# A change to a kernel

A Trainium2 kernel in Tile. Each change is traced through the code before it is run; then its result is given, and at the end why.

## The inputs

From the reference program:

~~~python
D_MODEL = 2048
BATCH = 1
SEQ = 512
DEPTH = 1
DEC_BATCH = 8
DEC_SEQ = 4
PAST_LEN = 4096
PAGE_SIZE = 128
M_HEADS = 4
M_WIDTH = D_MODEL
M_HEAD_DIM = M_WIDTH // M_HEADS
M_CHUNK = 64
A_HEADS = 32
A_HEAD_DIM = 64
A_KV_HEADS = 4
A_GROUP = A_HEADS // A_KV_HEADS
A_WIDTH = A_HEADS * A_HEAD_DIM
A_KV_WIDTH = A_KV_HEADS * A_HEAD_DIM
WINDOW = 128
DN_ALPHA = (2.0 * DEPTH) ** 0.25
DN_BETA = (8.0 * DEPTH) ** -0.25
LN_EPS = 1e-5
SPLITS = (M_WIDTH, M_WIDTH, M_WIDTH, M_WIDTH, M_WIDTH,
          A_WIDTH, A_KV_WIDTH, A_KV_WIDTH, A_WIDTH,
          D_MODEL, D_MODEL,
          M_HEADS, M_HEADS)
SPLIT_SCALES = (1.0, 1.0, DN_BETA, 1.0, 1.0,
                1.0, 1.0, DN_BETA, 1.0,
                1.0, 1.0,
                1.0, 1.0)
IN_COLS = sum(SPLITS)
kernel_name = 'hybrid_mlstm_swa_decode_step'
_drawn_inputs = setup_inputs
def setup_inputs(seed: int = 0) -> dict:
    key = jax.random.key(seed)
    ks = jax.random.split(key, 18)
    f32 = jnp.float32
    wb = min(WINDOW, PAST_LEN)
    col_scale = jnp.concatenate([jnp.full((w,), s, f32) for w, s in zip(SPLITS, SPLIT_SCALES)])
    return {
        'x_prompt': jax.random.normal(ks[0], (BATCH, SEQ, D_MODEL), f32),
        'x_sample': jax.random.normal(ks[1], (DEC_BATCH, DEC_SEQ, D_MODEL), f32),
        'state_mlstm_C': jax.random.normal(ks[2], (DEC_BATCH, M_HEADS, M_HEAD_DIM, M_HEAD_DIM), f32),
        'state_mlstm_n': jax.random.normal(ks[3], (DEC_BATCH, M_HEADS, M_HEAD_DIM), f32),
        'state_mlstm_m': 0.5 * jax.random.normal(ks[4], (DEC_BATCH, M_HEADS), f32),
        'state_attn_k': jax.random.normal(ks[5], (DEC_BATCH, wb, A_KV_HEADS, A_HEAD_DIM), f32),
        'state_attn_v': 0.6 * jax.random.normal(ks[6], (DEC_BATCH, wb, A_KV_HEADS, A_HEAD_DIM), f32),
        'w_in': jax.random.normal(ks[7], (D_MODEL, IN_COLS), f32) * (D_MODEL ** -0.5) * col_scale,
        'b_igate': 0.1 * jax.random.normal(ks[8], (M_HEADS,), f32),
        'b_fgate': jnp.linspace(3.0, 6.0, M_HEADS, dtype=f32) + 0.1 * jax.random.normal(ks[9], (M_HEADS,), f32),
        'mlstm_norm_w': 1.0 + 0.1 * jax.random.normal(ks[10], (M_WIDTH,), f32),
        'attn_sinks': 0.5 * jax.random.normal(ks[11], (A_HEADS,), f32),
        'w_proj_m': jax.random.normal(ks[12], (M_WIDTH, D_MODEL), f32) * (M_WIDTH ** -0.5) * DN_BETA,
        'w_proj_a': jax.random.normal(ks[13], (A_WIDTH, D_MODEL), f32) * (A_WIDTH ** -0.5) * DN_BETA,
        'w_out': jax.random.normal(ks[14], (D_MODEL, D_MODEL), f32) * (D_MODEL ** -0.5) * DN_BETA,
        'ln_w': 1.0 + 0.1 * jax.random.normal(ks[15], (D_MODEL,), f32),
        'ln_b': 0.1 * jax.random.normal(ks[16], (D_MODEL,), f32),
    }
def setup_inputs(seed=0):
    import zlib
    import numpy as np
    out = dict(_drawn_inputs(seed))
    spreads = {}
    factors = {'mlstm_norm_w': 8.0, 'attn_sinks': 8.0, 'w_proj_a': 3.275}
    for name, (base, spread) in spreads.items():
        noise = np.random.default_rng([zlib.crc32(name.encode()), seed]).standard_normal(out[name].shape)
        drawn = base * np.exp(spread * noise) if base else spread * noise
        out[name] = __import__('jax').numpy.asarray(drawn.astype(out[name].dtype))
    for name, factor in factors.items():
        out[name] = (out[name] * factor).astype(out[name].dtype)
    return out
~~~

## The kernel

This version passes the check below. Parts that the changes do not touch are left out, as marked.

~~~python
# ... lines 1 to 4 stand in the diff
F32 = mybir.dt.float32
F32R = mybir.dt.float32r
AF = mybir.ActivationFunctionType
ALU = mybir.AluOpType
D = 2048
SEQ = 512
NB = 8
NTS = 4
NS = NB * NTS
T = SEQ + NS
HT = T // 2
# ... lines 16 to 22 left out
QM, KM, VM, OM, ZM, QA, KA, VA_, ZA, GM, GA, GI = (
# ... lines 24 to 30 left out
def constants():
# ... lines 32 to 46 left out
    same = (own[:, None] // 4 == tt[None, :] // 4) & (own[:, None] <= tt[None, :])
# ... lines 48 to 52 left out
    for at, low in ((C_R + 10, part >= 2), (C_R + 12, part % 2 == 1)):
        c[:, at], c[:, at + 1] = low, np.where(low, -1.0, 1.0)
    c[:, C_Q:C_Q + 128] = np.where(tok[:, None] == tok[None, :], 0.25, 0.0)
    return c
def build(tc, nc, i, o, dbg=None):
    es = ExitStack()
    with es:
        _build(tc, nc, i, o, es)
def _build(tc, nc, i, o, es):
    PSUM = bass.MemoryType.PSUM
    ALL = slice(0, 128)
    def pool(stack, name, bufs, space=None, side=None):
        kw = {"space": space} if space is not None else {}
        if space is None:
            kw["side"] = side or "right"
            kw["reuse_waits"] = "tile"
        return stack.enter_context(tc.tile_pool(name=name, bufs=bufs, **kw))
    y_p, y_s, C_p, n_p, m_p, kb_p, vb_p, C_s, n_s, m_s, kb_s, vb_s = o
    V, A, G, PE = nc.vector, nc.scalar, nc.gpsimd, nc.tensor
    cst = pool(es, "cst", 1, side="left")
    esL = es.enter_context(ExitStack())
    act = pool(esL, "act", 8, side="left")
    wr = pool(es, "wr", 3)
    wp = pool(es, "wp", 2)
    evp = pool(es, "ev", 3)
    psB = pool(es, "psB", 4, PSUM)
# ... lines 79 to 93 stand in the diff
        count[0] += 1
        return f"{s}_{count[0]}"
    def sm():
        return psB.tile([128, 512], F32, tag="sm", name=nm("sm"))
    def ev(n=T):
        return evp.tile([128, n], F32, tag="ev", name=nm("ev"))
    def r32(ap):
        return ap.bitcast(F32)
    def two(ap):
        return ap.rearrange("p (a b) -> p a b", a=2)
    def blk(ap, n=4):
        return ap.rearrange("p (b x) -> p b x", b=n)
    live = []
    def spawn(g):
        live.append(g)
    state = {}
    def tick():
        for g in list(live):
            if next(g, StopIteration) is StopIteration:
                live.remove(g)
    def drain():
        while live:
            tick()
# ... lines 117 to 120 left out
    bi = cst.tile([4, 2], F32, name="bi")
# ... lines 122 to 139 left out
    d_vr = dr.tile([T, 256], F32, name="d_vr")
    d_ks = dr.tile([NS, 256], F32, name="d_ks")
# ... lines 142 to 149 left out
    d_n3 = dr.tile([8, 128, HT], F32, name="d_n3")
    d_s4 = dr.tile([8, 128, HT], F32, name="d_s4")
    def kview(name):
        return i[name].rearrange("(kt p) c -> p kt c", p=128)
    win = kview("w_in")
    def load_half(wv, c0, half):
        raw = wr.tile([128, 8, 128], F32, tag="raw", name=nm("raw"))
        state["load"] = nc.sync.dma_start(raw[:], wv[:, half * 8:half * 8 + 8, c0:c0 + 128])
        return raw
    def split(raw, p=None, tags=("wh", "wl")):
        p = p or wp
        wh = p.tile([128, 8, 128], F32R, tag=tags[0], name=nm("wh"))
        wl = p.tile([128, 8, 128], F32R, tag=tags[1], name=nm("wl"))
        state["wh"] = A.copy(wh[:], raw[:])
        state["wl"] = V.tensor_tensor(out=wl[:], in0=raw[:], in1=r32(wh[:]), op=ALU.subtract)
        return wh, wl
    @contextmanager
    def behind(*what):
        with ExitStack() as st:
# ... lines 169 to 174 stand in the diff
            for n, (a, b) in enumerate(((wh, xh), (wh, xl), (wl, xh))):
                for f, c, w in cols:
                    PE.matmul(ps[ALL, f, 0:w], a[:, kk], b(k, c, w),
                              start=(k == 0 and n == 0), stop=(k == 15 and n == 2))
            if (k + 1) % every == 0:
                tick()
# ... lines 181 to 192 stand in the diff
            raw = raws[half] or load_half(wv, c0, half)
            if prio:
                with tc.high_priority(offset=prio):
                    wh, wl = split(raw)
            else:
                wh, wl = split(raw)
            products(ps, half, wh, wl, xh, xl, cols, every)
        return ps
    def pv(ps, r=ALL):
        return ps[r, :, :272]
    def psamp(ps, r=ALL):
        return ps[r, 1, 240:272]
    def hilo(src, hi, lo, eng=None):
        A.copy(hi, src)
        (eng or V).tensor_tensor(out=lo, in0=src, in1=r32(hi), op=ALU.subtract)
    def act_tiles(p, s):
        return [p.tile([128, 4, T], F32R, tag="act", name=nm(s)) for _ in range(4)]
    def whole(tiles):
        return lambda k, c, w: tiles[k // 4][:, k % 4, c:c + w]
    def quad(p, s):
        return [p.tile([128, 8, HT], F32R, tag="act", name=nm(s + n)) for n in "hl"]
    a11, a21 = quad(act, "a11"), quad(act, "a21")
    xk2 = [[act.tile([128, 4, T], F32R, tag="act", name=nm("xk2")) for _ in range(2)] for _ in range(2)]
    def xview(p):
        def of(k, c, w):
            if k < 8:
                return (a11, a21)[c // HT][p][:, k, c % HT:c % HT + w]
            return xk2[p][k // 4 - 2][:, k % 4, c:c + w]
        return of
    xh, xl = xview(0), xview(1)
    esX = ExitStack()
    act2 = pool(esX, "act2", 6, side="left")
    s1, n2, n3 = quad(act2, "s1"), quad(act2, "n2"), quad(act2, "n3")
    esQ = ExitStack()
    wr2 = pool(esQ, "wr2", 3)
    pe_ = pool(esQ, "pe", 1)
    esG = ExitStack()
    t544 = pool(esG, "t544", 12)
    tx = pool(esG, "tx", 4)
    def t5(dt=F32, n=T):
        return t544.tile([128, n], dt, tag="t544", name=nm("t"))
    pxs = sm()
    raw0 = []
    xs_src = i["x_sample"].rearrange("b t d -> (b t) d")
    warm = sm()
    for _ in range(24):
        PE.transpose(warm[:, 0:128], ident, ident)
    for g in range(4):
        xt = []
        for t in range(4):
            x_ = t5(n=512)
            nc.sync.dma_start(x_[:], i["x_prompt"][0, t * 128:t * 128 + 128, g * 512:g * 512 + 512])
            xt.append(x_)
        xs = ev(512)
        nc.sync.dma_start(xs[:NS], xs_src[:, g * 512:g * 512 + 512])
        if g < 3:
            raw0.append(load_half(win, VA_ + 128 * (g // 2), g % 2))
        for q in range(4):
            pt = sm()
# ... lines 252 to 255 left out
            if g < 2:
                hilo(pt[:, 0:HT], a11[0][:, k], a11[1][:, k])
                hilo(pt[:, HT:SEQ], a21[0][:, k, 0:SEQ - HT], a21[1][:, k, 0:SEQ - HT])
            else:
                hilo(pt[:], xk2[0][g - 2][:, q, 0:SEQ], xk2[1][g - 2][:, q, 0:SEQ])
        k4 = slice(g * 4, g * 4 + 4)
        sdst = [a21[p][:, k4, SEQ - HT:HT] if g < 2 else xk2[p][g - 2][:, :, SEQ:T] for p in range(2)]
        hilo(blk(pxs[:, g * 128:g * 128 + 128]), *sdst)
    nc.sync.dma_start(cc[:, 128:C_Q], i["consts"][:, 128:C_Q])
    nc.sync.dma_start(bi[:, 0:1], i["b_igate"].unsqueeze(1))
    nc.sync.dma_start(bi[:, 1:2], i["b_fgate"].unsqueeze(1))
# ... lines 267 to 269 left out
    nc.sync.dma_start(sinkc[:], i["attn_sinks"].unsqueeze(1).to_broadcast([AH, NTS]))
# ... lines 271 to 273 left out
    A.copy(m8r[:], cc[:, C_R:C_R + 8])
    def gates_half(ps, half):
        raw = wr.tile([128, 8, 128], F32, tag="raw", name=nm("graw"))
        nc.sync.dma_start(raw[:, :, 0:8], win[:, half * 8:half * 8 + 8, GI:GI + 8])
        wa = wp.tile([128, 8, 128], F32R, tag="wh", name=nm("wga"))
        wb = wp.tile([128, 8, 128], F32R, tag="wl", name=nm("wgb"))
        G.memset(r32(wa[:]), 0.0)
        G.memset(r32(wb[:]), 0.0)
        for g in range(2):
            src = raw[:, :, g * 4:g * 4 + 4]
            hi = wa[:, :, g * 32:g * 32 + 4]
            A.copy(hi, src)
            A.copy(wb[:, :, g * 32:g * 32 + 4], src)
            V.tensor_tensor(out=wa[:, :, 64 + g * 32:68 + g * 32], in0=src, in1=r32(hi), op=ALU.subtract)
        for kk in range(8):
# ... lines 289 to 295 stand in the diff
            return t5(n=n)[:4]
        def b48(ap):
            return ap.rearrange("p (b t) -> p b t", t=NTS)
# ... lines 299 to 310 stand in the diff
        yield
        dd, s, s2, p, lf = row(), u, u2, row(), row()
        V.tensor_scalar(dd, e_, 2.0, None, op0=ALU.add)
        V.reciprocal(dd, dd)
        V.tensor_tensor(out=s, in0=e_, in1=dd, op=ALU.mult)
        V.tensor_tensor(out=s2, in0=s, in1=s, op=ALU.mult)
# ... lines 317 to 320 left out
        V.scalar_tensor_tensor(p, p, 1.0, s, op0=ALU.add, op1=ALU.mult)
        V.tensor_scalar(lf, fg, 0.0, None, op0=ALU.min)
# ... lines 323 to 327 left out
        G.memset(rst[:, SEQ:T:NTS], 0.0)
        V.tensor_tensor_scan(c, rst, lf, 0.0, ALU.mult, ALU.add)
        ap, d0 = lf, row()
        V.tensor_tensor(out=ap, in0=ig, in1=c, op=ALU.subtract)
        G.memset(d0, 0.0)
        V.tensor_copy(d0[:, 128:SEQ:128], c[:, 127:SEQ - 1:128])
        V.memset(d0[:, SEQ:T:NTS], NEG)
        am, M = p, fg
        V.tensor_copy(am, ap)
        V.tensor_tensor(out=am[:, SEQ:T:NTS], in0=ap[:, SEQ:T:NTS], in1=m0, op=ALU.max)
# ... lines 338 to 340 left out
        V.tensor_tensor(out=mrow, in0=c, in1=M, op=ALU.add)
        nc.sync.dma_start(m_p.rearrange("a h -> h a"), mrow[:, SEQ - 1:SEQ])
        nc.sync.dma_start(m_s.rearrange("b h -> h b"), mrow[:, SEQ + 3:T:NTS])
        T1, T2 = t5(), t5()
# ... lines 345 to 348 left out
        A1, A2, A3 = ig[:, 0:384], rst[:, 0:256], d0[:, 0:128]
        def bc128(r, n):
            return r.unsqueeze(2).to_broadcast([4, n, 128])
        V.tensor_tensor(out=blk(A1, 3), in0=blk(ap[:, 0:384], 3), in1=bc128(ce[:, 0:3], 3), op=ALU.add)
        V.tensor_tensor(out=blk(A2, 2), in0=blk(A1[:, 0:256], 2), in1=bc128(ce[:, 1:3], 2), op=ALU.add)
        V.tensor_tensor(out=blk(A3, 1), in0=blk(A2[:, 0:128], 1), in1=bc128(ce[:, 2:3], 1), op=ALU.add)
        wl_ = dd
        nML = nM[:, SEQ - 1:SEQ]
        for b, src in enumerate((A3, A2, A1, ap)):
            V.tensor_scalar(wl_[:, b * 128:b * 128 + 128], src[:, b * 128:b * 128 + 128], nML, None, op0=ALU.add)
        nMs = nM[:, SEQ + 3:T:NTS]
        V.tensor_tensor(out=b48(wl_[:, SEQ:T]), in0=b48(ap[:, SEQ:T]), in1=bc4(nMs), op=ALU.add)
        it, dc = am[:, 0:NS], am[:, NS:NS + NB]
        V.tensor_tensor(out=b48(it), in0=b48(nM[:, SEQ:T]), in1=bc4(m0), op=ALU.add)
        V.tensor_tensor(out=dc, in0=m0, in1=nMs, op=ALU.add)
# ... lines 364 to 366 left out
        A.activation(T2[32:36, SEQ:T], it, AF.Exp)
        A.activation(dc, dc, AF.Exp)
        V.tensor_copy(T1[0:4, :], ap)
        V.tensor_copy(T1[32:36, 0:384], A1)
        V.tensor_copy(T1[64:68, 0:256], A2)
        V.tensor_copy(T1[96:100, 0:128], A3)
        reps = []
        for src in (T2, T1, T2):
            rep = ev(128) if len(reps) < 2 else t5(n=128)
            if reps:
                V.tensor_copy(rep[:].rearrange("p (b r t) -> p b r t", b=NB, r=4),
                              src[:, SEQ:T].rearrange("p (b t) -> p b t", t=NTS).unsqueeze(2).to_broadcast([128, NB, 4, NTS]))
            else:
# ... lines 380 to 386 stand in the diff
            for b in range(4):
                PE.transpose(pt[:, b * 128:b * 128 + 128], src[:, b * 128:b * 128 + 128], ident)
            PE.transpose(pt2[:, 0:128], rep[:], ident)
            if src is T2:
                PE.transpose(pt2[:, 128:256], reps[2][:], ident)
                V.tensor_copy(colW[:, 0], pt2[:, 192:196])
                V.tensor_scalar(colW[:, 1], pt2[:, 192:196], cc[:, C_R + 10:C_R + 11], None, op0=ALU.mult)
            V.tensor_copy(dst[:, 0:4], pt[:].rearrange("p (b d x) -> p b d x", b=4, d=4)[:, :, 0:m, 0:4])
            V.tensor_copy(dst[:, 4], pt2[:, 0:128].rearrange("p (d x) -> p d x", d=4)[:, 0:m, 0:4])
        pd = sm()
# ... lines 397 to 400 left out
        pd2 = sm()
        PE.transpose(pd2[:8, 0:4], dc, ident[:4, :4])
        V.tensor_copy(dcc[:], pd2[:8, 0:4])
    def attn_values(kk, vt):
        yield
        yield
        pt, pt2 = sm(), sm()
        for b in range(4):
            PE.transpose(pt[:, b * 128:b * 128 + 128], vt[:, b * 128:b * 128 + 128], ident)
        PE.transpose(pt2[:32, 0:128], vt[:, SEQ:T], ident)
        cs = slice(kk * 128, kk * 128 + 128)
        vr, vs = ev(512), ev(128)
        A.copy(vr[:], pt[:])
        V.tensor_copy(vs[:32], pt2[:32, 0:128])
        nc.sync.dma_start(d_vr[0:SEQ, cs].rearrange("(b p) c -> p b c", p=128), blk(vr[:]))
        nc.sync.dma_start(d_vr[SEQ:T, cs], vs[:32])
        nc.sync.dma_start(vb_p[0].rearrange("t k d -> t (k d)")[:, cs], vr[:, 384:512])
    def attn_keys(kk, kt):
        nc.sync.dma_start(d_ka[kk], kt[:])
        yield
        yield
        pt = sm()
        PE.transpose(pt[:, 0:128], kt[:, 384:512], ident)
        PE.transpose(pt[:32, 128:256], kt[:, SEQ:T], ident)
        cs = slice(kk * 128, kk * 128 + 128)
        kr = ev(256)
# ... lines 427 to 429 left out
        nc.sync.dma_start(d_ks[:, cs], kr[:32, 128:256])
    def x_sums():
        for ch in range(4):
            ks_ = slice(ch * 2, ch * 2 + 2)
            r11, r21, r22 = (tx.tile([128, 2, HT], F32, tag="tx", name=nm("tx")) for _ in range(3))
            G.tensor_tensor(out=r21[:], in0=r32(a21[0][:, ks_]), in1=r32(a21[1][:, ks_]), op=ALU.add)
            k0 = (ch * 2) % 4
# ... lines 437 to 442 stand in the diff
            V.scalar_tensor_tensor(r21[:], r11[:], -1.0, r21[:], op0=ALU.mult, op1=ALU.subtract)
            hilo(r21[:], n3[0][:, ks_], n3[1][:, ks_])
            V.tensor_tensor(out=r11[:], in0=r11[:], in1=r22[:], op=ALU.subtract)
            hilo(r11[:], n2[0][:, ks_], n2[1][:, ks_])
            yield
    def last_sum(s4):
        for ch in range(4):
            ks_ = slice(ch * 2, ch * 2 + 2)
            r12, r2 = (tx.tile([128, 2, HT], F32, tag="tx", name=nm("tx"))[:] for _ in range(2))
            k0 = (ch * 2) % 4
            h12, l12 = (r32(xk2[p][ch // 2][:, k0:k0 + 2, 0:HT]) for p in range(2))
# ... lines 454 to 457 left out
            yield
    def ahead_of_sums():
        return tc.high_priority(offset=150)
    def gates_between(half):
        with ahead_of_sums():
# ... lines 463 to 485 stand in the diff
    def quarter(t):
        return lambda p, k: t[p][:, k]
    def side_by_side(c):
        return lambda p, k: xk2[p][k // 4][:, k % 4, c:c + HT]
    XS = [quarter(a11), quarter(s1), quarter(n2), side_by_side(0), quarter(n3), quarter(s4), side_by_side(HT)]
    BANK = [0, 1, 2, 0, 2, 1, 2]
    def raw2():
        return wr2.tile([128, 8, 128], F32, tag="raw2", name=nm("raw2"))
    def load_a(w):
        w["b11"], w["b12"] = (load_half(w["wv"], c0, 0) for c0 in (w["cA"], w["cB"]))
    def load_b(w):
        for n, c0 in (("b22", w["cB"]), ("b21", w["cA"])):
            w[n] = raw2()
            state["load"] = nc.sync.dma_start(w[n][:], w["wv"][:, 8:16, c0:c0 + 128])
# ... lines 500 to 515 left out
    def half_product(w, n):
        if n < 3:
            w["bank", n] = bank()
        ps = w["bank", BANK[n]][:, :HT]
        wh, wl = w.pop(("hl", n))
        x, first = XS[n], n in (0, 1, 2)
        for k in range(8):
            for p in range(2):
                PE.matmul(ps, wh[:, k], x(p, k), start=(first and k == 0 and p == 0), stop=False, skip_group_check=True)
        for k in range(8):
            PE.matmul(ps, wl[:, k], x(0, k), start=False, stop=(k == 7), skip_group_check=True)
    def gather(w, n):
        A0, D0, B0 = (w["bank", b][:, :HT] if ("bank", b) in w else None for b in range(3))
        sc = w["scale"]
        if n == 0:
            w["p1"] = pe_.tile([128, HT], F32, tag="p1", name=nm("p1"))
            A.activation(w["p1"][:], A0, AF.Copy, scale=sc)
            return
        if n == 1:
            w["O1"], w["O2"] = ev(), ev()
        c11, c21 = (w["O1"][:, c:c + HT] for c in (0, HT))
        c12, c22 = (w["O2"][:, c:c + HT] for c in (0, HT))
# ... lines 538 to 550 left out
            V.scalar_tensor_tensor(c21, B0, sc, p1, op0=ALU.mult, op1=ALU.subtract)
    AHEAD = 400
    def paired(work, first=iter(()), early=False):
        steps = [(w, n) for w in work for n in range(7)]
        ready = 0
        load_a(work[0])
# ... lines 557 to 563 stand in the diff
                next(first)
            p = at // 7 + 1
            if n == 4 and "fetch" in w:
                w["fetch"]()
            if p < len(work):
                if n == 3:
                    load_a(work[p])
                elif n == 4:
                    load_b(work[p])
            half_product(w, n)
            with tc.high_priority(offset=AHEAD):
                gather(w, n)
            next(first, None)
            if n == 6:
                w["end"](w["O1"], w["O2"])
            tick()
    esB = ExitStack()
    bp = {}
    def open_attention():
        for name, bufs in (("b1", 1), ("bs", 2), ("bt", 1), ("bq", 2), ("bm", 2)):
            bp[name] = pool(esB, name, bufs)
    def btile(p, shape, tag, dt=F32):
        return bp[p].tile(shape, dt, tag=tag, name=nm(tag))
    def scores_tile():
        return btile("bs", [128, 4, 256], "s")
    def kv_head(kvh):
        kk, r = kvh // 2, (kvh % 2) * 64
        raw = scores_tile()
        kraw = raw[:, 0:2].rearrange("p a b -> p (a b)")
        vraw = blk(raw[:, 2])
        for half in (0, 64):
            nc.sync.dma_start(kraw[half:half + 64], d_ka[kk, r:r + 64, 0:SEQ])
        nc.sync.dma_start(vraw, d_vr[0:SEQ, kvh * 64:kvh * 64 + 64].rearrange("(b p) c -> p b c", p=128))
# ... lines 597 to 601 left out
    def attention(k, qs, sz, kv):
# ... lines 603 to 605 left out
        for a in range(2):
# ... lines 607 to 609 left out
            mx, mn, sums = (btile("bm", [128, 4], t_) for t_ in ("mx", "mn", "sums"))
            h = slice(2 * k + a, 2 * k + a + 1)
            for j2 in (0, 2):
                pp = sm()
                w0s = [128 if j == 0 else 0 for j in (j2, j2 + 1)]
                for j, w0 in zip((j2, j2 + 1), w0s):
                    c0, k0 = (j % 2) * 256, max(j - 1, 0) * 128
# ... lines 617 to 619 left out
                for j, w0 in zip((j2, j2 + 1), w0s):
                    c0 = (j % 2) * 256
# ... lines 622 to 626 left out
        for a in range(2):
            s_, mx, mn, sums, h = st[a]
# ... lines 629 to 639 left out
        for a in range(2):
            s_ = st[a][0]
            ph, pl = (btile("bt", [128, 7, 128], t_, F32R) for t_ in ("ph", "pl"))
            for m0_, m1_ in ((0, 4), (4, 7)):
                pt = sm()
# ... lines 645 to 652 left out
            po = sm()
            for b in range(4):
                n = 256 if b < 3 else 128
                for m, p_ in enumerate((ph, pl)):
                    PE.matmul(po[:, b * 128:b * 128 + n], VA[:, b], p_[:, 2 * b:2 * b + n // 128],
                              start=(b == 0 and m == 0), stop=(b == 3 and m == 1), skip_group_check=True)
            rows_ = slice(a * 64, a * 64 + 64)
            A.copy(hT[rows_], po[64:128])
# ... lines 661 to 664 left out
    waiting = {}
    state.update(open=False, done=0, samples=False)
    def until(cond):
        while not cond():
            tick()
    def end_qz(k):
        def end(o1, o2):
            until(lambda: state["open"] and state["done"] == k)
            qs = []
            with tc.high_priority(offset=AHEAD):
                for a in range(2):
                    q = btile("bq", [128, T], "q", F32R)
                    own, oth = slice(a * 64, a * 64 + 64), slice(64 - a * 64, 128 - a * 64)
# ... lines 678 to 681 left out
            sz = btile("b1", [128, T], "sz")
            A.activation(sz[:], o2[:], AF.Sigmoid)
            V.tensor_tensor(out=sz[:], in0=o2[:], in1=sz[:], op=ALU.mult)
            nc.sync.dma_start(d_bra[k][:, SEQ:T], sz[:, SEQ:T])
            waiting[k] = (qs, sz)
        return end
# ... lines 688 to 695 stand in the diff
        state["open"] = True
        for k in range(16):
            if k % 4 == 0:
                kv = kv_head(k // 4)
            while k not in waiting:
                yield
            for _ in range(2 if k % 4 else 4):
                yield
            yield from attention(k, *waiting.pop(k), kv)
            state["done"] = k + 1
        esB.close()
        yield from sample_attention()
        esT.close()
        open_samples()
        state["samples"] = True
    esT = ExitStack()
    def sample_attention():
# ... lines 713 to 715 left out
        qas = t1.tile([128, 2, NB, GRP, NTS], F32, name="qas")
# ... lines 717 to 720 left out
        nc.sync.dma_start(vas[:], d_vr[SEQ:T])
        for kvh in range(KVH):
            half = slice((kvh % 2) * 64, (kvh % 2) * 64 + 64)
# ... lines 724 to 734 left out
        for _ in range(5):
            yield
        for j in range(2):
            V.tensor_scalar(qas[:, j], qraw[:, j].rearrange("p g (b t) -> p b g t", t=NTS), 0.125, None, op0=ALU.mult)
        def keysT(b2_):
            kTs = []
            for bb in range(2):
                pk = sm()
# ... lines 743 to 776 left out
        V.tensor_tensor(out=st[:, 1], in0=st[:, 1], in1=st[:, 2], op=ALU.add)
# ... lines 778 to 783 left out
        for _ in range(3):
            yield
        po = sm()
        for b in range(NB):
# ... lines 788 to 801 left out
            for kvh in range(KVH):
                dst = po[(kvh % 2) * 64:(kvh % 2) * 64 + 64, (kvh // 2) * 256 + b * 32:(kvh // 2) * 256 + b * 32 + 32]
# ... lines 804 to 806 left out
        for kvh in range(KVH):
            src = po[(kvh % 2) * 64:(kvh % 2) * 64 + 64, (kvh // 2) * 256:(kvh // 2) * 256 + 256].rearrange(
# ... lines 809 to 813 left out
    def layernorm_rows(n, den, em, parts, hn, w):
# ... lines 815 to 817 left out
        V.tensor_tensor(out=s[:, 0:1], in0=den, in1=s[:, 0:1], op=ALU.max)
# ... lines 819 to 825 left out
        V.tensor_tensor(out=s[:, 6:7], in0=s[:, 0:1], in1=s[:, 5:6], op=ALU.mult)
        V.scalar_tensor_tensor(s[:, 7:8], s[:, 2:3], -1.0, s[:, 6:7], op0=ALU.mult, op1=ALU.mult)
        c0 = 0
# ... lines 829 to 835 left out
        for name, bufs in (("s1p", 1), ("sC", 2), ("sw", 2)):
# ... lines 837 to 842 left out
        ct = sp["sC"].tile([128, 4, 512], F32, tag="C", name=nm("C"))
# ... lines 844 to 847 left out
    def four_parts(src):
        rep = st1([128, 4, 128], "rep")
# ... lines 850 to 857 left out
    def sample_prep(h, r):
# ... lines 859 to 866 left out
        for _ in range(2 if h else 4):
            yield
        rep = four_parts(ks_)
# ... lines 870 to 880 left out
        V.tensor_tensor(out=dl[:], in0=pb[:, 0:NS], in1=cc[:, C_SM:C_SM + NS], op=ALU.add)
        A.activation(dl[:], dl[:], AF.Exp, bias=colT1[:, 4, 0, h:h + 1])
        V.tensor_tensor(out=ds[:], in0=pS[:, 0:NS], in1=dl[:], op=ALU.mult)
# ... lines 884 to 913 left out
        V.tensor_tensor(out=den[:, 9:10], in0=pd[:NS, 0:1], in1=den[:, 8:9], op=ALU.add)
# ... lines 915 to 929 left out
        for _ in range(5):
# ... lines 931 to 934 left out
        V.tensor_tensor(out=gs[:], in0=blk(pt[:, 0:128]), in1=gs[:], op=ALU.mult)
# ... lines 936 to 964 left out
                    pC = r["sum"] = psA["sum"].tile([128, 512], F32, tag="sum", name=nm("sum"))
# ... lines 966 to 981 left out
        while h not in gated:
# ... lines 983 to 1023 left out
    def pair(cA, cB, end, scale=1.0):
        return dict(wv=win, cA=cA, cB=cB, scale=scale, end=end)
    def after(end, done):
        def both(o1, o2):
            end(o1, o2)
            done()
        return both
    def vkq(h):
        for c0, d_, sc in ((VM, d_v, 1.0), (KM, d_k, 1.0), (QM, d_q, MSCALE)):
            for c in (0, 2):
                k = h * 4 + c
                e = end_store(d_, k, d_, k + 1)
                if c == 2 and d_ is d_q:
                    e = after(e, lambda: chain_.extend((h,) if h < MH - 1 else (h, None)))
                yield pair(c0 + k * 128, c0 + k * 128 + 128, e, sc)
# ... lines 1039 to 1045 left out
    work = [fill.pop(0) for _ in range(3)]
    n_fill = len(fill)
    for k in range(16):
        work.append(pair(QA + k * 128, ZA + k * 128, end_qz(k)))
        while len(fill) > n_fill * (15 - k) // 16:
            work.append(fill.pop(0))
    for w in work:
        w["acc"] = True
    for part, h in ((oz, 0), (oz, 1), (vkq, 2), (vkq, 3), (oz, 2), (oz, 3)):
# ... lines 1055 to 1068 stand in the diff
        hs, los = act_tiles(p, "bh"), act_tiles(p, "bl")
        def steps():
            for k in range(KT):
                if k < len(ahead):
                    st = ahead[k]
                else:
                    st = tmp(k)
                    nc.sync.dma_start(st[:], src[k])
# ... lines 1077 to 1079 left out
    bah, bal, g_ = branch(d_bra, act, lambda k: ev(), ahead)
    for _ in g_:
        pass
# ... lines 1083 to 1085 left out
    esC = ExitStack()
    c5 = pool(esC, "c5", 2)
    esA = ExitStack()
# ... lines 1089 to 1092 left out
    def t5(dt=F32):
        return t544.tile([128, 512], dt, tag="t544", name=nm("t"))
    def f5(dt=F32):
        return wA2.tile([128, 512], dt, tag="f5", name=nm("f"))
# ... lines 1097 to 1105 left out
    def values(h, c, vt):
        pt = sm()
        for b in range(4):
            PE.transpose(pt[:, b * 128:b * 128 + 128], vt[:, b * 128:b * 128 + 128], ident)
        dst = (ALL, slice(None), c // 2, slice((c % 2) * 128, (c % 2) * 128 + 128))
        hilo(blk(pt[:]), vh[dst], vl[dst])
        yield
    def keys(h, c, kt):
        pt = sm()
# ... lines 1115 to 1117 left out
        V.tensor_tensor(out=blk(kw[:]), in0=blk(pt[:]), in1=colT2[:, 0:4, 2, h:h + 1].to_broadcast([128, 4, 128]),
                        op=ALU.mult)
# ... lines 1120 to 1134 left out
    def decays(h):
# ... lines 1136 to 1138 left out
        V.tensor_tensor(out=blk(dg[:]), in0=blk(pb[:]),
                        in1=cc[:, C_TRI:C_TRI + 128].unsqueeze(1).to_broadcast([128, 4, 128]), op=ALU.add)
        A.copy(pbs[:, 128:512], pb[:, 128:512])
        for b in range(4):
            for j in range(b, 4):
                src = dg if j == b else pbs
# ... lines 1145 to 1232 left out
    wm, wa_, wo = kview("w_proj_m"), kview("w_proj_a"), kview("w_out")
    spawn(mlstm())
    esE, esR, late = ExitStack(), ExitStack(), {}
    def fr():
        return late["fr"].tile([128, 2, HT], F32, tag="fr", name=nm("fr"))
# ... lines 1238 to 1251 left out
        for _ in range(3):
# ... lines 1253 to 1279 left out
    def split_form(f, raws, sign=1.0, pool_=False):
# ... lines 1281 to 1288 left out
    def beside_merge(f3, f4, f22):
        split_form(f3, chunks_of(d_n3), -1.0)
        raws = chunks_of(d_s4)
        yield
        yield
        split_form(f4, raws)
        raws = chunks_of(d_brm[8:16, :, HT:T])
        yield
        yield
        split_form(f22, raws, pool_=True)
        for _ in range(46):
            yield
        for q in range(4):
            yh_.append(act3.tile([128, 4, T], F32R, tag="act", name=nm("yh")))
            yl_.append(act3.tile([128, 4, T], F32R, tag="act", name=nm("yl")))
# ... lines 1304 to 1308 left out
    def merged(p):
        w = dict(wv=wm, cA=p * 256, cB=p * 256 + 128, scale=1.0, acc=True)
        def fetch():
            w["in"] = []
            for d_ in (d_sgm, d_t):
                for ct in (2 * p, 2 * p + 1):
                    st = fr()[:].rearrange("p a b -> p (a b)")
                    nc.sync.dma_start(st, d_[ct])
                    w["in"].append(st)
        def end(o1, o2):
            g1, g2, t1_, t2_ = w["in"]
            for ct, o, g, t_ in ((2 * p, o1, g1, t1_), (2 * p + 1, o2, g2, t2_)):
                V.tensor_tensor(out=g, in0=o[:], in1=g, op=ALU.mult)
                V.tensor_tensor(out=g, in0=g, in1=t_, op=ALU.add)
                if p < 7:
                    nc.sync.dma_start(d_y[ct], g)
                else:
                    late[ct] = g
        w.update(fetch=fetch, end=end)
        return w
# ... lines 1329 to 1335 stand in the diff
                V.tensor_tensor(out=sg[:, c], in0=ps[ALL, f, 0:HT], in1=sg[:, c], op=ALU.mult)
        nc.sync.dma_start(d_t[ct], sg[:])
        if "fr" not in late and (not live or ct == 15):
            drain()
            esA.close()
            act3 = pool(esE, "act3", 8)
            late["fr"] = pool(esR, "fr", 4)
# ... lines 1343 to 1345 left out
            spawn(first_forms(f11, f1, f2, f12))
    drain()
    f3, f4, f22 = (quad(act, n_) for n_ in ("f3", "f4", "f22"))
    XS = [quarter(f) for f in (f11, f1, f2, f12, f3, f4, f22)]
    with tc.manual_schedule(engines={PE.engine}):
        yh_, yl_ = [], []
        paired([merged(p) for p in range(8)], beside_merge(f3, f4, f22), early=True)
    wo_raw = [load_half(wo, 0, 0), load_half(wo, 128, 0), load_half(wo, 0, 1)]
    yh, yl = whole(yh_), whole(yl_)
    for ct in (14, 15):
        hilo(late[ct], yh_[3][:, ct % 4], yl_[3][:, ct % 4])
    esR.close()
    esL.close()
    esD = ExitStack()
# ... lines 1360 to 1363 left out
    zs, lwq, lbq = (d1.tile([128, 512], F32, name=nm("zs"))[:] for _ in range(3))
# ... lines 1365 to 1369 left out
    def load_rows(q):
        r, cs = slice(q * 32, q * 32 + 32), slice(q * 512, q * 512 + 512)
# ... lines 1372 to 1374 left out
    def load_ln():
# ... lines 1376 to 1378 left out
        for q in range(4):
            r, cs = slice(q * 32, q * 32 + 32), slice(q * 512, q * 512 + 512)
            nc.sync.dma_start(lwq[r], i["ln_w"][cs].partition_broadcast(32))
            nc.sync.dma_start(lbq[r], i["ln_b"][cs].partition_broadcast(32))
    CUT = ((0, 0, 256), (1, 256, 288))
    def add_residual(ct, ot, lo, hi):
# ... lines 1385 to 1391 left out
        if hi == 5:
            q, c0 = ct // 4, (ct % 4) * 128
# ... lines 1394 to 1401 left out
    def evac(ot, ps, parts=(0, 1)):
# ... lines 1403 to 1410 left out
    def moments(t):
# ... lines 1412 to 1415 left out
        else:
# ... lines 1417 to 1419 left out
            pm = sm()
# ... lines 1421 to 1427 left out
    def finish(t, chunks=CHUNKS):
# ... lines 1429 to 1435 left out
        dst = y_p[0, t * 128:t * 128 + 128, :]
        for c0, c1, on_pool in chunks:
            c = slice(c0, c1)
# ... lines 1439 to 1445 left out
            nc.sync.dma_start(dst[:, c], zt)
# ... lines 1447 to 1449 left out
    def add_rows(t):
        cs = slice(D - G3 * 128, D)
# ... lines 1452 to 1455 left out
    def rows_of(t, meanwhile):
        ps = rows[t] = sm()
        for k in range(KT):
            if k == 2:
                meanwhile()
            yk = slice(t * 128, t * 128 + 128)
            hi, lo = yh_[k // 4][:, k % 4, yk], yl_[k // 4][:, k % 4, yk]
            for n, (a, p) in enumerate(((hi, 0), (hi, 1), (lo, 0))):
                for c, w, b in ((0, 256, w2[k // 8][p][:, k % 8].rearrange("p g c -> p (g c)")),
                                (256, 128, w1[k // 8][p][:, k % 8])):
# ... lines 1466 to 1472 stand in the diff
                ws.append(split(wo_raw[half * 2 + ct]))
                if half == 0 and ct == 1:
                    wo_raw.append(load_half(wo, 128, 1))
                    load_rows(0)
            for k0 in (0, 4):
                for ps, (wh, wl) in zip(both, ws):
                    for kk in range(k0, k0 + 4):
                        k = half * 8 + kk
                        for n, (a, b) in enumerate(((wh, yh), (wh, yl), (wl, yh))):
                            for f, c, w in CUT:
                                PE.matmul(ps[ALL, f, 0:w], a[:, kk], b(k, c, w),
                                          start=(k == 0 and n == 0), stop=(k == 15 and n == 2))
        return both
    G3 = 3
    both = first_two()
    for ct in range(16 - G3):
        if ct < 2:
            ps = both[ct]
        else:
            raws = [load_half(wo, ct * 128, half) for half in range(2)]
            if ct % 3 == 0 and ct < 12:
# ... lines 1494 to 1500 stand in the diff
    w2 = [[wD.tile([128, 8, 2, 128], F32R, name=nm("w2")) for p in range(2)] for half in range(2)]
    w1 = []
    for g in range(G3):
        ct = 16 - G3 + g
        ps = sm()
        for half in range(2):
            raw = load_half(wo, ct * 128, half)
            if g < 2:
                wh, wl = (w[:, :, g] for w in w2[half])
                hilo(raw[:], wh, wl)
            else:
                w1.append(split(raw))
                wh, wl = w1[half]
            products(ps[:].unsqueeze(1), half, wh, wl, yh, yl, ((0, 256, 288),))
        ot = ev()
        A.copy(ot[:, 256:T], ps[:, 0:288])
        if g < G3 - 1:
            spawn(tail_task(ct, ot))
# ... lines 1519 to 1522 left out
    drain()
# ... lines 1524 to 1528 left out
_OUTS = [(1, SEQ, D), (NB, NTS, D), (1, MH, MD, MD), (1, MH, MD), (1, MH), (1, 128, KVH, HD), (1, 128, KVH, HD),
         (NB, MH, MD, MD), (NB, MH, MD), (NB, MH), (NB, 128, KVH, HD), (NB, 128, KVH, HD)]
def kernel(**inputs):
    import concourse.bacc as bacc
    import concourse.tile as tile
    from concourse.bass_utils import run_bass_kernel_spmd
# ... lines 1535 to 1543 left out
    outs = [nc.dram_tensor(f"out_{n}", s, F32, kind="ExternalOutput").ap() for n, s in enumerate(_OUTS)]
# ... lines 1545 to 1548 left out
~~~

## The check

Each version is built for the chip and then run in the instruction-level simulator with its race detector on. The run must end, and the outputs must be finite and agree with the reference within bounds. A version can fail by a data race, a semaphore race, a deadlock, NaN or inf, wrong values, a read of memory that it has not written, or a refusal by the build. The simulator fills memory that was never written with NaN and refuses most reads of bytes that still belong to an earlier tile. Tile gives a tile its slot at its first write; tiles of one tag take their slots in the order in which the code first writes them, while other ready work may be reordered; a deadlock over slots is found when the kernel is built.

## Change 1, to the kernel above

~~~diff
--- before.py
+++ after.py
@@ -1,4 +1,4 @@
-from contextlib import ExitStack, contextmanager
+from contextlib import ExitStack, contextmanager, nullcontext
 import numpy as np
 import concourse.bass as bass
 from concourse import mybir
@@ -79,15 +79,20 @@
     esP, psA = es.enter_context(ExitStack()), {}
     class Banks:
         def __init__(self, *tiles):
-            self.tiles = tiles
+            self.tiles = [t[:] for t in tiles]
         def __getitem__(self, at):
             return self.tiles[at[1]][at[0], at[2]]
+        def out(self, dst):
+            for f, t in enumerate(self.tiles):
+                c = slice(f * HT, f * HT + HT)
+                done = A.copy(dst[:, c], t[:, 0:HT])
+            return done
     def open_psum(pairs, name="psP"):
         esP.close()
-        psA["mm"] = pool(esP, name if pairs else "psA", pairs or 2, PSUM)
+        psA["mm"] = pool(esP, name, pairs, PSUM)
         if pairs == 3:
             psA["sum"] = pool(esP, "psS", 1, PSUM)
-    open_psum(False)
+    open_psum(3)
     dr = pool(es, "dr", 1, bass.MemoryType.DRAM)
     count = [0]
     def nm(s):
@@ -169,6 +174,12 @@
             for w in what:
                 st.enter_context(tc.issue_after(state[w].ins))
             yield
+    def held(g):
+        while True:
+            with behind("wh", "wl"):
+                if next(g, StopIteration) is StopIteration:
+                    return
+            yield
     def products(ps, half, wh, wl, xh, xl, cols, every=8):
         for kk in range(8):
             k = half * 8 + kk
@@ -181,12 +192,12 @@
     EVEN = ((0, 0, 272), (1, 272, 272))
     def bank():
         return psA["mm"].tile([128, 512], F32, tag="bank", name=nm("bank"))
-    def mm(single=False):
-        if single:
-            return Banks(bank(), bank())
-        return psA["mm"].tile([128, 2, 512], F32, tag="mm", name=nm("mm"))
-    def gemm(wv, c0, xh, xl, cols=EVEN, raws=(None, None), every=8, prio=0, before=None, single=False):
-        ps = mm(single)
+    def spare():
+        return psA["sum"].tile([128, 512], F32, tag="sum", name=nm("sum"))
+    def mm(last=None):
+        return Banks(bank(), (last or bank)())
+    def gemm(wv, c0, xh, xl, cols=EVEN, raws=(None, None), every=8, prio=0, before=None, last=None):
+        ps = mm(last)
         for half in range(2):
             if before:
                 before(half)
@@ -289,7 +300,7 @@
             k = half * 8 + kk
             for n, (a, b) in enumerate(((wa, xh), (wb, xl))):
                 for f, c, w in EVEN:
-                    PE.matmul(ps[:, f, :w], a[:, kk], b(k, c, w),
+                    PE.matmul(ps[f][:, :w], a[:, kk], b(k, c, w),
                               start=(k == 0 and n == 0), stop=(k == 15 and n == 1))
     def gates(ps):
         def row(n=T):
@@ -299,12 +310,15 @@
         def bc4(ap):
             return ap.unsqueeze(2).to_broadcast([4, NB, NTS])
         ig, fg, u, u2 = row(), row(), row(), row()
-        A.copy(two(u), ps[64:68, :, :272])
-        A.copy(two(u2), ps[96:100, :, :272])
-        V.scalar_tensor_tensor(two(ig), ps[0:4, :, :272], bi[:, 0:1], two(u), op0=ALU.add, op1=ALU.add)
-        V.scalar_tensor_tensor(two(fg), ps[32:36, :, :272], 0.0, two(u2), op0=ALU.add, op1=ALU.add)
+        for f in range(2):
+            c = slice(f * HT, f * HT + HT)
+            A.copy(u[:, c], ps[f][64:68, :HT])
+            A.copy(u2[:, c], ps[f][96:100, :HT])
+            V.scalar_tensor_tensor(ig[:, c], ps[f][0:4, :HT], bi[:, 0:1], u[:, c], op0=ALU.add, op1=ALU.add)
+            V.scalar_tensor_tensor(fg[:, c], ps[f][32:36, :HT], 0.0, u2[:, c], op0=ALU.add, op1=ALU.add)
         V.tensor_scalar(fg, fg, bi[:, 1:2], None, op0=ALU.add)
-        yield
+        for _ in range(8):
+            yield
         e_ = row()
         A.activation(e_, fg, AF.Abs)
         A.activation(e_, e_, AF.Exp, scale=-1.0)
@@ -380,7 +394,7 @@
                 V.tensor_copy(rep[:].rearrange("p (r t) -> p r t", r=4),
                               src[:, SEQ:T].unsqueeze(1).to_broadcast([128, 4, NS]))
             reps.append(rep)
-        for _ in range(4):
+        for _ in range(10):
             yield
         for src, rep, dst, m in ((T2, reps[0], colT2, 3), (T1, reps[1], colT1, 4)):
             pt, pt2 = sm(), sm()
@@ -437,6 +451,7 @@
             h22, l22 = (r32(xk2[p][ch // 2][:, k0:k0 + 2, HT:T]) for p in range(2))
             V.tensor_tensor(out=r22[:], in0=h22, in1=l22, op=ALU.add)
             G.tensor_tensor(out=r11[:], in0=r32(a11[0][:, ks_]), in1=r32(a11[1][:, ks_]), op=ALU.add)
+            yield
             V.tensor_tensor(out=r22[:], in0=r22[:], in1=r21[:], op=ALU.subtract)
             hilo(r22[:], s1[0][:, ks_], s1[1][:, ks_])
             yield
@@ -463,23 +478,25 @@
             gates_half(gates_ps, half)
     for kk in range(2):
         ps = gemm(win, VA_ + kk * 128, xh, xl, raws=((raw0[0], raw0[1]), (raw0[2], None))[kk], every=4, prio=150 * kk,
-                  before=gates_between if kk else None)
+                  before=gates_between if kk else None, last=spare if kk else None)
         if kk == 0:
-            spawn(x_sums())
-            gates_ps = mm()
+            sums = held(x_sums())
+            spawn(sums)
+            gates_ps = sm(), sm()
         vt = ev()
         with ahead_of_sums():
-            A.copy(two(vt[:]), pv(ps))
+            ps.out(vt)
         spawn(attn_values(kk, vt))
+    gates_ = held(gates(gates_ps))
+    next(gates_)
     for kk in range(2):
-        ps = gemm(win, KA + kk * 128, xh, xl, every=4, prio=150)
+        ps = gemm(win, KA + kk * 128, xh, xl, every=4, prio=150, last=spare if kk else None)
         kt = ev()
         with ahead_of_sums():
-            A.copy(two(kt[:]), pv(ps))
+            state["out"] = ps.out(kt)
         spawn(attn_keys(kk, kt))
-    drain()
-    for src, dst in ((d_ks, kb_s), (d_vr[SEQ:T], vb_s)):
-        nc.sync.dma_start(dst[:, 124:128].rearrange("b t k d -> b t (k d)"), src.rearrange("(b t) c -> b t c", t=NTS))
+    while sums in live:
+        tick()
     nc.sync.dma_start(kb_s[:, 0:124], i["state_attn_k"][:, NTS:128])
     nc.sync.dma_start(vb_s[:, 0:124], i["state_attn_v"][:, NTS:128])
     s4 = quad(act, "s4")
@@ -557,7 +574,7 @@
         load_b(work[0])
         for at, (w, n) in enumerate(steps):
             while ready < min(at + 3, len(steps)):
-                with tc.high_priority(offset=AHEAD):
+                with tc.high_priority(offset=AHEAD), (behind("wh", "wl") if at == 0 else nullcontext()):
                     prepare(*steps[ready])
                 ready += 1
             if early and at == 0:
@@ -688,8 +705,6 @@
     def attentions():
         while gates_ in live:
             yield
-        for _ in last:
-            pass
         esG.close()
         sp["pz"] = pool(esQ, "pz", 1)
         open_attention()
@@ -1055,14 +1070,23 @@
         work += part(h)
     work += merge_gates[7:]
     last = last_sum(s4)
-    gates_ = gates(gates_ps)
-    next(gates_)
     spawn(gates_)
-    spawn(attentions())
+    def then_attentions():
+        while any(g.__name__ in ("attn_values", "attn_keys") for g in live):
+            yield
+        for src, dst in ((d_ks, kb_s), (d_vr[SEQ:T], vb_s)):
+            nc.sync.dma_start(dst[:, 124:128].rearrange("b t k d -> b t (k d)"), src.rearrange("(b t) c -> b t c", t=NTS))
+        yield from attentions()
+    spawn(then_attentions())
     spawn(samples())
+    def behind_keys(g):
+        while True:
+            with behind("out"):
+                if next(g, StopIteration) is StopIteration:
+                    return
+            yield
     with tc.manual_schedule(engines={PE.engine}):
-        open_psum(3)
-        paired(work, last)
+        paired(work, behind_keys(last))
         drain()
     open_psum(4, "psQ")
     def branch(src, p, tmp, ahead=()):
@@ -1329,7 +1353,7 @@
     for ct in range(16):
         sg = c5t()
         nc.sync.dma_start(sg[:], d_sga[ct])
-        ps = gemm(wa_, ct * 128, bah, bal, every=2, prio=150 if "fr" in late else 0, single=True)
+        ps = gemm(wa_, ct * 128, bah, bal, every=2, prio=150 if "fr" in late else 0)
         with tc.high_priority(offset=AHEAD):
             for f in range(2):
                 c = slice(f * HT, f * HT + HT)
@@ -1466,7 +1490,7 @@
                     PE.matmul(ps[:, c:c + w], a, b, start=(k == 0 and n == 0 and c == 0),
                               stop=(k == KT - 1 and n == 2 and c > 0), skip_group_check=True)
     def first_two():
-        both = [mm(True), mm(True)]
+        both = [mm(), mm()]
         for half in range(2):
             ws = []
             for ct in range(2):
@@ -1494,7 +1518,7 @@
                 load_rows(ct // 3)
             elif ct == 10:
                 load_ln()
-            ps = gemm(wo, ct * 128, yh, yl, cols=CUT, raws=raws, single=True)
+            ps = gemm(wo, ct * 128, yh, yl, cols=CUT, raws=raws)
         ot = ev()
         evac(ot, ps)
         spawn(residual_task(ct, ot))
~~~

### Trace

**Step 1. Hunks in order.**
- The import gains `nullcontext`.
- `Banks` stores `t[:]` and gains `out`. `open_psum(3)` runs at the start: tag "bank" with 3 slots, tag "sum" with 1.
- `held` wraps a generator in `behind("wh","wl")`.
- `mm(single)` becomes `mm(last)`, and `spare()` draws from tag "sum".
- `gates_half` and `gates` index `ps[f]`. The first wait goes from 1 yield to 8, the second from 4 to 10.
- `x_sums` gains a yield per chunk.
- The V and K loops use `spare` and `ps.out`. `gates_ps` becomes two `sm()` tiles, and `next(gates_)` moves up. `drain()` becomes a loop on `sums`.
- `paired` wraps its first prepares.
- `attentions` loses its `last` loop and is wrapped. `last` is wrapped by `behind_keys`.
- Later gemms drop `single=True`.

**Step 2. PSUM space.** `psB` has 4 banks, `psP` 3 and `psS` 1, so 8 in all, the count the Trainium skill gives per partition. Before, two `[128,2,512]` tiles also took 4. `open_psum(4, "psQ")` closes `esP` first. This fits.

**Step 3. Do the V and K gemms starve on banks?** V0 takes bank, bank; V1 bank, sum; K0 bank, bank; K1 bank, sum. Each is released by `ps.out`, two ACT copies of columns 0:272 into `dst[:, 0:272]` and `[:, 272:544]`. All 544 columns of `vt` are written. No gemm needs a bank beyond its predecessor's evacuation, so these progress.

**Step 4. Do `gates_ps = sm(), sm()` starve "sm"?** The first write is in `gates_half(0)`, before half 0 of V1. `attn_values(0)` yields twice, on the two ticks of half 0, and takes `pt, pt2` on the third tick. That makes 2 + 2 of 4 slots. `next(gates_)` then reads both gate tiles before K0 in code order. Closed by that line.

**Step 5. Operands in `gates`.** `V.scalar_tensor_tensor(ig[:, c], ps[f][0:4, :HT], bi[:, 0:1], u[:, c], ...)` has one PSUM tensor input, one SBUF tensor input and a pointer scalar, which the one-PSUM-input rule allows. `ps[f][:, :w]` has w = 272, and each f starts its own bank with `start`. Halves 0:272 and 272:544 match EVEN. The values agree with the old two-bank form.

**Step 6. Names and generators.** `gates_` and `sums` are the `held` objects, so `in live` tests work. `attn_values` and `attn_keys` are spawned bare, so their `__name__` matches. `state["out"]` is set before `behind_keys` first runs. `last_sum` has four chunks and is advanced once per step, well before `esG.close()`, which waits for `gates_`.

**Step 7. What is left live when `paired` begins?** `x_sums` now yields 3 × 4 = 12 times. V1, K0 and K1 give 4 ticks each, 12 in all, so the `while sums in live` loop ticks once. `attn_keys(1)` has then reached its first yield. In `paired`, tick 1 brings it to its second yield and tick 2 transposes `kt`. The "ev" tag has three slots (`evp = pool(es, "ev", 3)`): `kt1`, then `O1`, `O2` of pair 0 at n = 1, then `kr`. `kr` takes the slot of `kt1`, whose transposes stand on PE after step 1, with no bank needed from pair 1. This clears.

**Step 8. Do the two gate waits fit the "ev" slots?** `rep = ev(128) if len(reps) < 2 else t5(n=128)` takes two "ev" slots, and only `PE.transpose(pt2[:, 0:128], rep[:], ident)`, after the second wait, frees them. Each pair takes two more at n = 1: `w["O1"], w["O2"] = ev(), ev()`.

Old count: `next(gates_)` stops at the sole yield. Tick 1 (after step 0) writes the reps, and tick 5 (after step 4, pair 0) transposes them. `O2` waits for that, but no bank of pair 1 is needed before step 7. It progresses.

New count: `next(gates_)` stops at yield 1 of 8. Ticks 1 to 7 reach yield 8. Tick 8 comes after step at = 7, which is pair 1, n = 0; it writes the reps and stops at yield 1 of 10. Ticks 9 to 17 reach yield 10. Tick 18, after step at = 17 (pair 2, n = 3), emits the transposes.

**Step 9. What happens between ticks 8 and 18?** Code order in tag "ev" is pair 0 `O1`, `O2`; rep0; rep1; pair 1 `O1'`, `O2'` (step 8). Pair 0's two are freed by `w["end"]`. Then rep0, rep1 and `O1'` fill all three slots. `O2'` has no slot until rep0 is transposed.

`O2'` holds c12 and c22, which pair 1's gathers must write by n = 6 (step 13). Lines 538 to 550 are left out, so which bank feeds which quarter is not seen. All products of a pair lie in its three banks, with only P1 copied to `p1`. A gather writing `O2'` from a bank therefore keeps that bank.

Pair 2 asks for its three banks at n = 0, 1, 2, that is steps 14 to 16: `if n < 3: w["bank", n] = bank()`. Tag "bank" has 3 slots, so all three of pair 1's must be free by step 16.

**Step 10. Can PE do the transposes early?** `paired` runs under `tc.manual_schedule(engines={PE.engine})`, whose name and use say that PE keeps code order. The transposes then stand behind the half products of steps 14 to 17. The cycle: pair 2's matmul waits for a pair 1 bank, the bank for the gather into `O2'`, `O2'` for rep0's slot, rep0 for a transpose behind that matmul.

**Step 11. How firm is the count?** One more tick would put the reps after `O1'`, `O2'` (step 8), with the transposes after step 18, before pair 3 needs banks; that would progress. The result thus rests on no yield hiding in the left-out lines of `gates`. Nothing between `spawn(gates_)` and `paired` ticks, and no `end` before work[3] calls `until`.

**Step 12. Remaining places.** `gemm(..., cols=CUT)` uses two "bank" tiles of 4 in psQ and `first_two` all four, as they did with `single`. `spare` is not used after K1, so the "sum" slot is free for the sample code.

**Step 13. Weighing.** No value, bounds or legality fault was found. The slot cycle of steps 8 to 10 is met on every schedule that keeps PE in code order, and the build detects slot cycles. The forecast is a deadlock over "ev", uncertain by one tick and by the unseen gather lines.

Verdict before the run: it deadlocks (chance of passing: 36 in 100).

### Result

The version deadlocked.

~~~text
DeadlockException: Deadlock detected!
Tile wh_220_1735 (needed by I-1737, InstTensorCopy from kernel.py::168) is waiting for a slot of tag 'wh' of pool 'wp' (bufs=2); all of that tag's slots are held by wh_213_1672, wh_216_1702.
Tile raw_254_1996 (needed by I-1997, InstDMACopy from kernel.py::162) is waiting for a slot of tag 'raw' of pool 'wr' (bufs=3); all of that tag's slots are held by raw_218_1706, raw_219_1708, raw_253_1994.
Tile raw2_226_1797 (needed by I-1798, InstTensorTensor from kernel.py::522) is waiting for a slot of tag 'raw2' of pool 'wr2' (bufs=3); all of that tag's slots are held by raw2_195_1490, raw2_222_1739, raw2_223_1741.
Tile ev_212_1669 (needed by I-1701, InstTensorScalarPtr from kernel.py::560) is waiting for a slot of tag 'ev' of pool 'ev' (bufs=3); all of that tag's slots are held by ev_198_1564, ev_199_1566, ev_211_1668.
If the tiles on a line above must be live at the same time, raise bufs= for their tag or give some of them another tag.
  line 1569, in kernel: with tile.TileContext(nc, schedule_with_timeline_sim=True) as tc:
~~~

## Trying a fix

Steps 8 to 10 found it: ev_198_1564 and ev_199_1566 are the reps, ev_211_1668 and ev_212_1669 a pair's O1 and O2. I-1701 starves; held wh_213_1672 suggests PE stalls within that pair. The ten-yield second wait is at fault; the transposes must come sooner, so four returns.

~~~diff
--- before.py
+++ after.py
@@ -395,5 +395,5 @@
                               src[:, SEQ:T].unsqueeze(1).to_broadcast([128, 4, NS]))
             reps.append(rep)
-        for _ in range(10):
+        for _ in range(4):
             yield
         for src, rep, dst, m in ((T2, reps[0], colT2, 3), (T1, reps[1], colT1, 4)):
~~~

The first wait of eight moves the gate work seven ticks, exactly one pair's seven products. With four yields restored, the reps and their transposes meet the same places within a pair as in the passing version, whatever yields the left-out lines likely hold, so the "ev" slots should turn over. No space is added. The risk is a later fault that the deadlock hid, in the new order edges or in the bank and spare tiles. Chance of passing: 80 in 100.

The patched version passed the check.

The run confirms that the ten-yield wait set off the cycle and that a wait of four ends it; the patched version was not run on a chip. It cures the fault, adds no order, and gives up only the longer second wait. Its safety rests on the place of the gate work within a pair: the reps still share "ev", so `rep = ev(128) if len(reps) < 2 else t5(n=128)` is another place to mend.

## Why change 1 failed

The deciding rule is that a slot stays held until its tile's last use. It comes from how Tile hands out the three slots of "ev": two reps leave one for `O1` and `O2`, and PE keeps code order under `tc.manual_schedule`. The earlier kernel had the same `rep` line; its four-step wait was short enough where it fell, though four steps that begin at n = 1 would reach n = 4 too.

On a chip. The build stops while the instructions are being ordered, so no program exists and nothing reaches a chip.

The trace in hindsight. Steps 8 to 10 decided it: the "ev" cycle is the right cause. Step 11, "that would progress", is false: reps after step 8 mean transposes after step 18, while pair 2 asks for `O1` and `O2` at step 15 and reaches n = 4 at step 18. Ten ticks span n = 1 to n = 4 from any start, so the count needed no exact tick.

Step 10's "pair 2's matmul waits for a pair 1 bank" is likely too late: I-1701 comes just before raw_218 and raw_219, likely the `load_a` of n = 3, and the stall fits n = 4 of the same pair, which by `BANK` adds into the bank of n = 2. Step 8's tick numbers pass over the printed `yield` after the Abs and Exp activations in `gates`, and rest on left-out lines besides: ids 1672, 1702, 1735 give about 30 per step, so reps at 1564 lie about three steps before 1668, not one.

Step 8's old count fails as well: reps after step 0 and transposes after step 4 would hold `O2` back past n = 4 of pair 0, so "It progresses" does not follow from it. The old kernel passed likely because further yields in left-out lines put its reps elsewhere. The patched version keeps that place within a pair, since the first wait adds seven ticks and a pair has seven steps.

To carry over. When yields are added between a tile's write and its last read in a generator ticked by an in-order loop, count the slots that loop takes from the same tag within that window. If the window can span an allocation and a later step that cannot run until that tile is written, and the tag has too few slots for the held tiles and the loop's own, then shorten the wait, add slots, or give the held tiles another tag.
